# A change to a kernel

A Trainium2 kernel in Tile. Each change is traced through the code before it is run; then its result is given, and at the end why.

## The inputs

From the reference program:

~~~python
D_MODEL = 1024
BATCH = 1
SEQ = 512
DEPTH = 1
SB_HEADS = 8
SB_HEAD_DIM = 64
SB_WIDTH = SB_HEADS * SB_HEAD_DIM
MLA_HEADS = 8
MLA_NOPE_DIM = 64
MLA_ROPE_DIM = 32
MLA_V_DIM = 64
MLA_Q_RANK = 384
MLA_KV_RANK = 256
MLA_QK_DIM = MLA_NOPE_DIM + MLA_ROPE_DIM
MLA_WIDTH = MLA_HEADS * MLA_V_DIM
ROPE_THETA = 10000.0
Q_BLOCK = 128
N_GROUPS = 4
EXPERTS_PER_GROUP = 8
N_EXPERTS = N_GROUPS * EXPERTS_PER_GROUP
TOP_K_IN_GROUP = 2
D_EXPERT = 256
DEEPNORM_ALPHA = (2.0 * DEPTH) ** 0.25
DEEPNORM_BETA = (8.0 * DEPTH) ** -0.25
LN_EPS = 1e-5
RMS_EPS = 1e-6
IN_SPLITS = (SB_WIDTH, SB_WIDTH, SB_WIDTH, MLA_Q_RANK, MLA_KV_RANK, MLA_ROPE_DIM, D_MODEL, D_MODEL)
IN_COLS = sum(IN_SPLITS)
N_MOD = 6
kernel_name = "hybrid_sb_mla_hmoe_deepnorm_adaln"
~~~

The reference program's inputs, by name, type and shape:

~~~text
x: float32 [1, 512, 1024]
c: float32 [1, 1024]
positions: int32 [1, 512]
w_ada: float32 [1, 1024, 6144]
b_ada: float32 [1, 6144]
w_in: float32 [1, 1024, 4256]
mla_q_norm_g: float32 [1, 384]
w_q_up: float32 [1, 384, 768]
mla_kv_norm_g: float32 [1, 256]
w_kv_up: float32 [1, 256, 1024]
w_branch_sb: float32 [1, 512, 1024]
w_branch_mla: float32 [1, 512, 1024]
w_out: float32 [1, 1024, 1024]
ln1_g: float32 [1, 1024]
ln1_b: float32 [1, 1024]
w_router_group: float32 [1, 1024, 4]
b_router_group: float32 [1, 4]
w_router_expert: float32 [1, 1024, 32]
b_router_expert: float32 [1, 32]
w_exp_gate: float32 [1, 32, 1024, 256]
w_exp_up: float32 [1, 32, 1024, 256]
w_exp_down: float32 [1, 32, 256, 1024]
ln2_g: float32 [1, 1024]
ln2_b: float32 [1, 1024]
~~~

## The kernel

This version passes the check below. Parts that the changes do not touch are left out, as marked.

~~~python
import math
from collections import deque
from contextlib import ExitStack
import concourse.bass as bass
import concourse.tile as tile
from concourse import mybir
from concourse.bass import ds
from concourse.bass_types import dram_disjoint_views
from concourse.masks import make_identity
from concourse._compat import with_exitstack
F32 = mybir.dt.float32
F32R = mybir.dt.float32r
BF16 = mybir.dt.bfloat16
I32 = mybir.dt.int32
# ... lines 15 to 17 left out
AX = mybir.AxisListType
PSUM = bass.MemoryType.PSUM
DRAM = bass.MemoryType.DRAM
P = 128
D = 1024
S = 512
NT = S // P
KD = D // P
H = 8
HP = H // 2
NE = 32
DE = 256
CAP = 64
NSLOT = 2 * S
NPAD = NSLOT + 64
NF, NTL = 6, 3
YO = 14 * 192 + 2 * 128 + 8 * 96 + 8 * 64
NOVR = 640
NY = YO + NOVR
# ... lines 37 to 40 left out
ALPHA = 2.0 ** 0.25
# ... lines 42 to 50 left out
def tile_layer(ctx: ExitStack, tc: tile.TileContext, x, c, positions, w_ada, b_ada, w_in, mla_q_norm_g, w_q_up,
# ... lines 52 to 55 left out
    PE, ACT, DVE, POOL, SP = nc.tensor, nc.scalar, nc.vector, nc.gpsimd, nc.sync
    def gran(tag, shape, dtype=F32, name=None):
        return mp.tile([P] + shape, dtype, name=name or tag, tag=tag, bufs=1)
# ... lines 59 to 65 left out
    def tmp(tag, shape, dtype=F32, name=None):
        return mp.tile([P] + shape, dtype, name=name or tag, tag=tag, bufs=2)
# ... lines 68 to 70 left out
    cp = ctx.enter_context(tc.tile_pool(name="cp", bufs=1))
    mp = ctx.enter_context(tc.tile_pool(name="mp", bufs=1))
    dr = ctx.enter_context(tc.tile_pool(name="dr", bufs=1, space=DRAM))
# ... lines 74 to 76 left out
    ident = cp.tile([P, P], F32, name="ident")
# ... lines 78 to 92 left out
    POOL.affine_select(triu, triu, [[1, P]], ALU.is_gt, 0.0, base=0, channel_multiplier=-1)
    onesb = cp.tile([P, P], BF16, name="onesb")
    POOL.memset(onesb, 1.0)
    onesf = cp.tile([P, P], F32, name="onesf")
# ... lines 97 to 106 left out
        u.row = row_
        row_ += P * u.ntl
    units = [pairs[0], pairs[1], pairs[2], quads[0], pairs[3], quads[1], pairs[4], pairs[5], pairs[6], pairs[7], quads[2], quads[3]]
    Ys = dr.tile([2 * S, D], F32, name="Ys")
    Yv = dr.tile([NOVR, D], F32, name="Yv")
    zero = [(y, lo) for y, n in ((Ys, 2 * S), (Yv, NOVR)) for lo in range(0, n, P)]
    def zero_fill(n):
        for y, lo in zero[:n]:
# ... lines 115 to 129 left out
    ps = tc.tile_pool(name="ps", bufs=1, space=PSUM)
    ps_ = ps.__enter__()
    def pt(tag, bufs, name):
        return ps_.tile([P, 512], F32, tag=tag, bufs=bufs, name=name)
# ... lines 134 to 164 left out
    rtx = cp.tile([P, 1280], F32, name="rtx")
# ... lines 166 to 198 left out
        ACT.activation(part(uh, j), px, AF.Identity, bias=sh1c[:, j:j + 1], scale=s1c[:, j:j + 1])
# ... lines 200 to 204 left out
        lo = tmp("wlo", [768], F32R, "w1l")
# ... lines 206 to 215 left out
    class Queue:
# ... lines 217 to 220 left out
        def ahead(self, i, ns=2):
            for n in range(i, min(i + 1 + ns, len(self.items))):
                it = self.items[n]
# ... lines 224 to 226 left out
            for n in range(i, min(i + ns, len(self.items))):
                it = self.items[n]
# ... lines 229 to 427 left out
    def split_kr():
        raw = raws["kr"]
        ext = raw[:, :, P:256]
        for lo, a, n in ((0, 0, 32), (32, 0, 32), (64, 0, 32), (96, 16, 16), (112, 0, 16)):
# ... lines 432 to 443 left out
    for i, key, off, lo, n in ((3, "d3", 0, C_KVD, 256), (4, "d3", P, C_KVD, 256), (0, "d0", 0, C_QD, 256), (1, "d0", P, C_QD, 256), (2, "d2", 0, C_QD + 256, P)):
# ... lines 445 to 453 left out
    with tc.manual_schedule(engines={mybir.EngineType.Activation}):
        fq.until("k3")
        ACT.activation(rtab, ang, AF.Sin, scale=rc[:, 2:3])
# ... lines 457 to 502 left out
    def attention(score, v, oh, ol, npull, lag, before=None):
# ... lines 504 to 523 left out
    def weights_sb(z, W):
        be = tmp("be", [512], F32, "be")
        al = tmp("al", [512], F32, "al")
# ... lines 527 to 649 left out
    def score_mla(h, i):
# ... lines 651 to 654 left out
        st = mp.tile([P, 4], F32, name="st", tag="st", bufs=4)
# ... lines 656 to 677 left out
    gate1, gate2 = gate[:, 0, :], gate[:, 1, :]
# ... lines 679 to 691 left out
    wg = rt2[:, 320:640].rearrange("p (k n) -> p k n", n=40)
# ... lines 693 to 722 left out
    xhd = dr.tile([S, D], F32, name="xhd")
    xnd = dr.tile([S // 2, D], F32, name="xnd")
# ... lines 725 to 746 left out
    stats = {}
    for t in range(NT):
        stats[t] = cp.tile([P, 2, 6], F32, name=f"stats{t}")
# ... lines 750 to 756 left out
        hi, lo = wo[nh, k // 4]
        mh, ml = mixh[:, k, t * P:(t + 1) * P], mixl[t // 2][:, k, (t % 2) * P:(t % 2 + 1) * P]
        for n, (u_, w_) in enumerate(((mh, hi), (ml, hi), (mh, lo))):
# ... lines 760 to 762 left out
    etags = ["B2", "B3", "G3", "G0", "G1", "W0", "raw", "raw", "R4", "R5", "W1", "B0", "Q1", "G2", "B1"]
    NG = len(etags)
    egran = {}
# ... lines 766 to 772 left out
    def gran_tile(i):
        sl = i % NG
        if sl not in egran:
            egran[sl] = (tmp if etags[sl] == "raw" else gran)(etags[sl], [2 * D], F32, f"ex{sl}")
        return egran[sl]
    gval = {}
    def load_gran(i, eng=None):
# ... lines 780 to 782 left out
        sl = i % NG
        gran_tile(i)
        kw = {}
        if eng is not None:
            if ("n", e) not in gval:
                gval["n", e] = SP.value_load(cni[0:1, e:e + 1], min_val=0, max_val=S)
            kw = dict(cond=gval["n", e] > 0)
        if e < NF:
            wsel = lambda w_, k: w_[0, e].rearrange("(p k) f -> p k f", k=k)
        else:
            if ("e", e) not in gval:
                gval["e", e] = SP.value_load(eid[0:1, e:e + 1], min_val=0, max_val=NE - 1)
            er = gval["e", e]
            wsel = lambda w_, k: w_[0][ds(er, 1)].rearrange("a (p k) f -> (a p) k f", k=k)
        if q < 2:
            t = egran[sl].rearrange("p (s k f) -> p s k f", s=2, k=4)
            for s_, w_ in enumerate((w_exp_gate, w_exp_up)):
                SP.dma_start(t[:, s_], wsel(w_, KD)[:, 4 * q:4 * q + 4, :], **kw)
        else:
            t = egran[sl].rearrange("p (k d) -> p k d", k=2)
            SP.dma_start(t, wsel(w_exp_down, 2), **kw)
        ew[e, q] = t
    for nh, kh in ((0, 0), (0, 1), (1, 0), (1, 1)):
        fq.add("wo", load_wo(nh, kh), lambda: 0, lambda w: iter(()))
    fq.until("ymla")
    for nh, kh in ((0, 0), (0, 1)):
        load_wo(nh, kh)() if ("wo", nh, kh) not in raws else None
        split_wo(nh, kh)
    a4 = [pt(t, 2, f"o{n}") for n, t in enumerate(("z", "z", "t", "t"))]
# ... lines 812 to 814 left out
    for k in range(KD):
        if k == 4:
            split_wo(1, 0)
            lng1 = gran("W1", [2, D], F32, "lng1")
# ... lines 819 to 821 left out
            for n, v in enumerate((ln1_g, ln1_b)):
                SP.dma_start(lng1[:, n], v[0].partition_broadcast(P))
            ACT.activation(lng1, lng1, AF.Copy, scale=ALPHA)
# ... lines 825 to 833 left out
    for lo, us in ((0, pairs), (16, quads[0:3]), (28, quads[3:4])):
        POOL.iota(rtab_s[:, lo:lo + len(us) * us[0].nb], [[384, len(us)], [us[0].r, us[0].nb]], base=us[0].row, channel_multiplier=0,
                  allow_small_or_imprecise_dtypes=True)
    iot = cp.tile([P, P], F32, name="iot")
    POOL.iota(iot, [[1, P]], base=0, channel_multiplier=0, allow_small_or_imprecise_dtypes=True)
    pcol = cp.tile([P, 1], F32, name="pcol")
    POOL.iota(pcol, [[0, 1]], base=0, channel_multiplier=1, allow_small_or_imprecise_dtypes=True)
    kc = cp.tile([P, 36], F32, name="kc")
    for o, v in ((kc[:, 0:32], iot[:, 0:32]), (kc[:, 32:33], pcol)):
        POOL.tensor_scalar(o, v, -32768.0, float(NF) * 32768.0, ALU.mult, ALU.add)
        POOL.tensor_scalar(o, o, 0.0, None, ALU.max)
        POOL.tensor_tensor(o, o, v, ALU.subtract)
    POOL.tensor_copy(kc[:, 33:34], pcol)
    pcol1 = kc[:, 32:33]
    tcon = cp.tile([P, 8], F32, name="tcon")
    for t in range(NT):
        POOL.memset(tcon[:, 2 * t:2 * t + 2], float(P * t))
    mv = cp.tile([P, NT, 4], F32, name="mv")
# ... lines 852 to 860 left out
    def norm1(t):
        r = xr[t // 2][:, t % 2, :]
        m = mv[:, t, :]
        DVE.bn_aggr(m[:, 0:2], stats[t])
        ACT.activation(m[:, 2:3], m[:, 1:2], AF.Sqrt, bias=epsr[:, 1:2])
        DVE.reciprocal(m[:, 2:3], m[:, 2:3])
        DVE.scalar_tensor_tensor(m[:, 3:4], m[:, 0:1], -1.0, m[:, 2:3], ALU.mult, ALU.mult)
        DVE.scalar_tensor_tensor(c2, cs0, m[:, 3:4], cs1, ALU.mult, ALU.add)
    def norm1_out(t):
        r = xr[t // 2][:, t % 2, :]
        m = mv[:, t, :]
        v = tmp("wlo", [D], F32, "xh")
        ACT.activation(v.rearrange("p (k q) -> p k q", k=KD), r.rearrange("p (q k) -> p k q", k=KD), AF.Identity,
                       bias=m[:, 3:4], scale=m[:, 2:3])
        POOL.dma_start(xhd[t * P:(t + 1) * P, :], v)
        if t < 2:
            ACT.activation(r, r, AF.Identity, bias=m[:, 3:4], scale=m[:, 2:3])
    def norm1_affine(t):
        r = xr[t // 2][:, t % 2, :]
        for n, op in ((0, ALU.mult), (1, ALU.add)):
            DVE.tensor_tensor(r, r, lng1[:, n], op)
        POOL.dma_start(xnd[t * P:(t + 1) * P, :], r)
    def affine_t(dst, src, tag, name):
        for hh in range(2):
            px = pt(tag, 2, name)
            for k in range(4):
                PE.transpose(px[:, k * P:(k + 1) * P], src[:, (hh * 4 + k) * P:(hh * 4 + k + 1) * P], ident)
            for k in range(4):
                kk = hh * 4 + k
                if hh:
                    ACT.activation(dst(kk), px[:, k * P:(k + 1) * P], AF.Identity, bias=vc[:, 1, kk:kk + 1], scale=vc[:, 0, kk:kk + 1])
                else:
                    DVE.tensor_scalar(dst(kk), px[:, k * P:(k + 1) * P], vc[:, 0, kk:kk + 1], vc[:, 1, kk:kk + 1], ALU.mult, ALU.add)
    vTs, pls = {}, {}
    def route_half(t, hh):
        r = xr[t // 2][:, t % 2, :]
        if hh == 0:
            vTs[t] = tmp("whi", [KD, P], F32, "vT")
            pls[t] = pt("t", 2, "pl")
        px = pt("z", 2, "pu")
        for k in range(4):
            PE.transpose(px[:, k * P:(k + 1) * P], r[:, (hh * 4 + k) * P:(hh * 4 + k + 1) * P], ident)
        pv = px.rearrange("p (k n) -> p k n", k=4)
        DVE.tensor_copy(vTs[t][:, 4 * hh:4 * hh + 2, :], pv[:, 0:2])
        ACT.copy(vTs[t][:, 4 * hh + 2:4 * hh + 4, :], pv[:, 2:4])
        for k in range(4 * hh, 4 * hh + 4):
            PE.matmul(pls[t][:, 0:40], vTs[t][:, k, :], wg[:, k, :], start=(k == 0), stop=(k == KD - 1))
    def route(t):
        L = Lg[:, t, :]
        DVE.scalar_tensor_tensor(L, pls[t][:, 0:40], mv[:, t, 2:3], c2, ALU.mult, ALU.add)
# ... lines 911 to 913 left out
        DVE.tensor_scalar(ixf[:, t, 0:4], iot[:, 0:4], ixf[:, t, 0:1], NEG, ALU.not_equal, ALU.mult)
        el = L[:, 8:40].rearrange("p (g e) -> p g e", g=4)
        DVE.tensor_tensor(el, el, ixf[:, t, 0:4].unsqueeze(2).to_broadcast([P, 4, 8]), ALU.add)
# ... lines 917 to 919 left out
        for j in range(2):
            DVE.tensor_scalar(A[:, t, j, :], iot[:, 0:32], ixf[:, t, j:j + 1], None, ALU.is_equal)
# ... lines 922 to 925 left out
    ah = {t: pt("fil", 2, "oh") for t in range(2)}
# ... lines 927 to 929 left out
    for t in range(NT):
        a = ah[t] if t < 2 else pt("fil", 2, "oh")
# ... lines 932 to 950 left out
    with tc.manual_schedule(engines={mybir.EngineType.Pool}):
        norm1_out(NT - 1)
        POOL.memset(gran_tile(13)[0:1, 0:1], 0.0)
    def count(*ts):
        for t in ts:
# ... lines 956 to 963 left out
    with tc.manual_schedule(engines={mybir.EngineType.DVE}):
# ... lines 965 to 967 left out
        DVE.tensor_tensor(cnt[:, 1, :], cnt[:, 1, :], cnt[:, 0, :], ALU.subtract)
        DVE.tensor_scalar(cnt[:, 1, 2:32], cnt[:, 1, 2:32], cnt[:, 0, 1:2], None, ALU.subtract)
        rk = cp.tile([P, NT, 32], F32, name="rk")
        DVE.tensor_tensor(rk, prk[:, 0:128].rearrange("p (t e) -> p t e", t=NT), cnt[:, 1, :].unsqueeze(1).to_broadcast([P, NT, 32]), ALU.add)
        DVE.tensor_scalar(rk[:, :, 1], prk[:, 0:128].rearrange("p (t e) -> p t e", t=NT)[:, :, 1], -1.0, float(NSLOT - 1), ALU.mult, ALU.add)
        posf = cp.tile([P, NT, 2], F32, name="posf")
        pm_ = ring("w")[:, 0:2 * P].rearrange("p (t j e) -> p t j e", t=NT, j=2)
        DVE.tensor_tensor(pm_, A, rk.unsqueeze(2).to_broadcast([P, NT, 2, 32]), ALU.mult)
        DVE.reduce_sum(posf, pm_, axis=AX.X)
# ... lines 977 to 980 left out
        DVE.tensor_scalar(hlf[:, 0, :], hlf[:, 0, :], MAGIC, None, ALU.subtract)
        DVE.scalar_tensor_tensor(hlf[:, 1, :], hlf[:, 0, :], -float(P), pf8, ALU.mult, ALU.add)
        lo1 = tmp("al", [8, P], BF16, "lo1")
        DVE.tensor_tensor(lo1, iot.unsqueeze(1).to_broadcast([P, 8, P]), hlf[:, 1, :].unsqueeze(2).to_broadcast([P, 8, P]), ALU.is_equal)
        hi1 = cp.tile([P, 8, 3, 8], BF16, name="hi1")
        DVE.tensor_tensor(hi1[:, :, 0, :], iot[:, 0:8].unsqueeze(1).to_broadcast([P, 8, 8]), hlf[:, 0, :].unsqueeze(2).to_broadcast([P, 8, 8]), ALU.is_equal)
        DVE.tensor_scalar(hi1[:, :, 1, :], hi1[:, :, 0, :], pcol, None, ALU.mult)
        DVE.tensor_tensor(hi1[:, :, 2, :], hi1[:, :, 0, :], tcon.unsqueeze(2).to_broadcast([P, 8, 8]), ALU.mult)
# ... lines 989 to 992 left out
        gidx = cp.tile([P, 8], I32, name="gidx")
        gidx_at = DVE.tensor_tensor(gidx, gif[:, 0, :], gif[:, 1, :], ALU.add).ins
    fl = cp.tile([1, 16], I32, name="fl")
    posy = cp.tile([P, NT, 2], F32, name="posy")
    row0 = identb.bitcast(F32)[:, 0:32]
    yo = onesf.rearrange("p (a e) -> p a e", a=4)
    ks = ring("sc")
    k32 = ks[0:32].rearrange("p (a e) -> p a e", e=32)
    row = lambda ap, n: ap.unsqueeze(1).to_broadcast([32, n, 32])
    col = lambda ap, n: ap.unsqueeze(2).to_broadcast([32, n, 32])
    i32 = ident[0:32, 0:32]
    cols = kc[0:32]
    with tc.issue_after(gidx_at), tc.manual_schedule(engines={mybir.EngineType.DVE}):
        DVE.scalar_tensor_tensor(ks[:, 0:32], cnt[:, 0, :], 32.0, kc[:, 0:32], ALU.mult, ALU.add)
        DVE.tensor_tensor(k32[:, 1:3], cnt[0:32], row(i32, 2), ALU.mult)
        DVE.reduce_sum(cols[:, 34:36], k32[:, 1:3], axis=AX.X)
        DVE.tensor_scalar(cols[:, 32:33], cols[:, 34:35], 32.0, cols[:, 32:33], ALU.mult, ALU.add)
        DVE.tensor_scalar(k32[:, 3], k32[:, 0], cols[:, 32:33], None, ALU.is_gt)
        DVE.reduce_sum(cols[:, 0:1], k32[:, 3], axis=AX.X)
        DVE.tensor_scalar(k32[:, 4], iot[0:32, 0:32], cols[:, 0:1], None, ALU.is_equal)
        DVE.tensor_tensor(k32[:, 5:8], row(k32[:, 4], 3), col(cols[:, 33:36], 3), ALU.mult)
        PE.matmul(prk[:, 256:352], onesf[0:32], k32[:, 5:8], start=True, stop=True)
        DVE.tensor_tensor(k32[:, 8], k32[:, 4], rtab_s, ALU.mult)
        DVE.reduce_sum(cols[:, 1:2], k32[:, 8], axis=AX.X)
        DVE.tensor_tensor(k32[:, 8], i32, cols[:, 1:2].to_broadcast([32, 32]), ALU.mult)
        PE.matmul(prk[:, 352:384], onesf[0:32], k32[:, 8], start=True, stop=True)
        by_slot = prk[:, 256:352].rearrange("p (a e) -> p a e", a=3)
        DVE.tensor_copy(cni, by_slot[:, 1])
        DVE.tensor_reduce(fl[:, 0:8], cni[0:1, 0:16].rearrange("p (u b) -> p u b", b=2), AX.X, ALU.max)
        DVE.tensor_reduce(fl[:, 8:12], cni[0:1, 16:32].rearrange("p (u b) -> p u b", b=4), AX.X, ALU.max)
        DVE.tensor_copy(eid, by_slot[:, 0])
        for t in range(NTL):
            for lo, hi, r in ((0, 16, 64), (16, 32, 32)):
                DVE.tensor_scalar(sti[:, t, lo:hi], by_slot[:, 2, lo:hi], float(r * t), float(NSLOT), ALU.add, ALU.min)
        DVE.tensor_copy(row0, prk[:, 352:384])
    def y_rows():
        y2 = gate1[:, 0:512].rearrange("p (a t e) -> p a t e", a=4, t=NT)
        DVE.tensor_scalar(pcol1, pcol, 1.0, None, ALU.add)
        bc = lambda ap: ap.unsqueeze(1).to_broadcast([P, NT, 32])
        rk3, sel_, pm_ = y2[:, 0], y2[:, 1], y2[:, 2:4]
        DVE.tensor_scalar(yo[:, 0, :], cnt[:, 0, :], float(-CAP * NTL), 0.0, ALU.add, ALU.max)
        DVE.tensor_tensor_scan(yo[:, 1, :], yo[:, 0, :], yo[:, 0, :], 0.0, ALU.add, ALU.bypass)
        DVE.tensor_tensor(yo[:, 1, :], yo[:, 1, :], yo[:, 0, :], ALU.subtract)
        DVE.tensor_scalar(yo[:, 1, :], yo[:, 1, :], float(YO - CAP * NTL), None, ALU.add)
        DVE.tensor_scalar(yo[:, 3, :], row0, float(quads[0].row), None, ALU.is_ge)
        DVE.tensor_scalar(yo[:, 2, :], yo[:, 3, :], -32.0, 64.0, ALU.mult, ALU.add)
        DVE.tensor_scalar(yo[:, 3, :], yo[:, 3, :], 32.0, 64.0, ALU.mult, ALU.add)
        DVE.tensor_tensor(rk3, rk, bc(cnt[:, 1, :]), ALU.subtract)
        DVE.tensor_scalar(rk3[:, :, 1], rk[:, :, 1], -1.0, float(NSLOT - 1), ALU.mult, ALU.add)
        DVE.tensor_tensor(sel_, rk3, bc(yo[:, 2, :]), ALU.is_ge)
        DVE.tensor_tensor(pm_[:, 0], rk3, bc(yo[:, 2, :]), ALU.subtract)
        DVE.tensor_tensor(pm_[:, 0], pm_[:, 0], bc(yo[:, 2, :]), ALU.is_ge)
        DVE.tensor_tensor(pm_[:, 0], pm_[:, 0], sel_, ALU.add)
        DVE.tensor_tensor(pm_[:, 0], pm_[:, 0], bc(yo[:, 3, :]), ALU.mult)
        DVE.tensor_tensor(yo[:, 3, :], row0, yo[:, 1, :], ALU.subtract)
        DVE.tensor_tensor(pm_[:, 0], pm_[:, 0], bc(yo[:, 3, :]), ALU.add)
        DVE.tensor_scalar(sel_, rk3, float(CAP * NTL), None, ALU.is_lt)
        DVE.tensor_tensor(sel_, sel_, pm_[:, 0], ALU.mult)
        DVE.tensor_tensor(rk3, rk3, bc(yo[:, 1, :]), ALU.add)
        DVE.tensor_tensor(rk3, rk3, sel_, ALU.add)
        for j in range(2):
            DVE.tensor_tensor(pm_[:, j], A[:, :, j, :], rk3, ALU.mult)
            DVE.reduce_sum(posy[:, :, j], pm_[:, j], axis=AX.X)
    yix = msk_mla.bitcast(I32)[:, 0:NYT]
    yhl = msk_mla.bitcast(F32)[:, 40:56].rearrange("p (a n) -> p a n", a=2)
    trow = msk_mla.bitcast(F32)[:, 56:64]
    def y_index():
        p8 = posy.rearrange("p t j -> p (t j)")
        POOL.iota(trow.rearrange("p (t j) -> p t j", j=2), [[P, NT], [S, 2]], base=0, channel_multiplier=0, allow_small_or_imprecise_dtypes=True)
        DVE.tensor_scalar(yhl[:, 0, :], p8, 1.0 / P, -0.49609375, ALU.mult, ALU.add)
        DVE.tensor_scalar(yhl[:, 0, :], yhl[:, 0, :], MAGIC, None, ALU.add)
        DVE.tensor_scalar(yhl[:, 0, :], yhl[:, 0, :], MAGIC, None, ALU.subtract)
        DVE.scalar_tensor_tensor(yhl[:, 1, :], yhl[:, 0, :], -float(P), p8, ALU.mult, ALU.add)
        lo = gate1[:, 512:1024].bitcast(BF16).rearrange("p (n m) -> p n m", n=8)
        DVE.tensor_tensor(lo, iot.unsqueeze(1).to_broadcast([P, 8, P]), yhl[:, 1, :].unsqueeze(2).to_broadcast([P, 8, P]), ALU.is_equal)
        hi = gate1[:, 0:8 * NYT].bitcast(BF16).rearrange("p (n a c) -> p n a c", n=8, a=2)
        DVE.tensor_tensor(hi[:, :, 1, :], iot[:, 0:NYT].unsqueeze(1).to_broadcast([P, 8, NYT]), yhl[:, 0, :].unsqueeze(2).to_broadcast([P, 8, NYT]), ALU.is_equal)
        DVE.tensor_scalar(hi[:, :, 0, :], hi[:, :, 1, :], pcol1, None, ALU.mult)
        DVE.tensor_tensor(hi[:, :, 1, :], hi[:, :, 1, :], trow.unsqueeze(2).to_broadcast([P, 8, NYT]), ALU.mult)
        return lo, hi
    def y_index_out(lo, hi):
# ... lines 1074 to 1077 left out
        yf = gate1[:, 320:320 + 2 * NYT].rearrange("p (a n) -> p a n", a=2)
        DVE.tensor_scalar(yf[:, 0], px3[:, 0], 0.5, float(4 * NY), ALU.is_lt, ALU.mult)
        DVE.scalar_tensor_tensor(yf[:, 1], px3[:, 0], -1.0, yf[:, 0], ALU.add, ALU.add)
        DVE.tensor_tensor(yix, px3[:, 1], yf[:, 1], ALU.add)
    XAB = [gran(t, [4, NPAD], F32, f"X{t}") for t in ("RA", "RB")]
    for t in XAB:
        POOL.memset(t[:, :, NSLOT:NPAD], 0.0)
    xgs = {}
    def gather(*ns):
        for n in ns:
            xgs[n] = tmp("wlo" if n > 3 else "whi", [D], F32, "xg")
            POOL.indirect_dma_start(out=xgs[n], out_offset=None, in_=xhd[:, :],
                                    in_offset=bass.IndirectOffsetOnAxis(ap=gidx[:, n:n + 1], axis=0),
                                    bounds_check=S - 1, oob_is_err=False)
    def gathered(tags, *ns):
        for n in ns:
            affine_t(lambda k: XAB[k // 4][:, k % 4, n * P:(n + 1) * P], xgs[n], tags[n % len(tags)], "pxg")
    wt = cp.tile([P, NT, 7], F32, name="wt")
    eg = cp.tile([P, NT, 4], F32, name="eg")
    def combine_weights():
        DVE.tensor_tensor(eg, Lg[:, :, 0:4], gm[:, :, 0:1].to_broadcast([P, NT, 4]), ALU.subtract)
        ACT.activation(eg, eg, AF.Exp)
        DVE.reduce_sum(wt[:, :, 0], eg, axis=AX.X)
        DVE.tensor_tensor(wt[:, :, 1], em[:, :, 1], em[:, :, 0], ALU.subtract)
# ... lines 1102 to 1104 left out
        DVE.reciprocal(wt[:, :, 5], wt[:, :, 4])
        DVE.tensor_tensor(wt[:, :, 6], wt[:, :, 5], wt[:, :, 2], ALU.mult)
    w12 = (wt[:, :, 5], wt[:, :, 6])
    NOV, TOV, OV0 = 12, 5, CAP * NTL
    NB = 32 * TOV
    ov = cp.tile([P, NOV, 4], F32, name="ov")
    ovi = cp.tile([1, NOV, 2], I32, name="ovi")
    ovn = cp.tile([1, 1], I32, name="ovn")
    pq = posf[:, 0, :]
    with tc.issue_after(gidx_at):
        DVE.tensor_scalar(pq[:, 0:1], pcol, -2.0, float(CAP - 1), ALU.mult, ALU.add)
        DVE.memset(pq[:, 1:2], 1.0)
    ovt = gate1[:, 0:5 * 32 * TOV].rearrange("p (a e k) -> p a e k", a=5, e=32)
    def overflow_list():
        over = ovt
        for k in range(TOV):
            lim = float(OV0 + CAP * k)
            DVE.tensor_scalar(over[:, 0, :, k], cnt[:, 0, :], lim, None, ALU.is_gt)
            DVE.tensor_scalar(over[:, 2, :, k], cnt[:, 1, :], lim, None, ALU.add)
            DVE.memset(over[:, 2, 1, k:k + 1], float(NSLOT - CAP) - lim)
            DVE.tensor_scalar(over[:, 3, :, k], cnt[:, 0, :], lim, None, ALU.subtract)
            DVE.tensor_scalar(over[:, 4, :, k], yo[:, 1, :], lim - YO, None, ALU.add)
        has = over[:, 0].rearrange("p e k -> p (e k)")
        at = over[:, 1].rearrange("p e k -> p (e k)")
        DVE.tensor_tensor_scan(at, has, has, 0.0, ALU.add, ALU.bypass)
        DVE.tensor_copy(ovn, at[0:1, NB - 1:NB])
        DVE.tensor_tensor(at, at, has, ALU.mult)
    def overflow_item(j):
        over = ovt
        mp_ = tmp("al", [2, 32, TOV], F32, "mp_")
        mm, pr = mp_[:, 0], mp_[:, 1]
        DVE.tensor_scalar(mm, over[:, 1], float(j + 1), None, ALU.is_equal)
        for q, v in enumerate((iot[:, 0:32].unsqueeze(2).to_broadcast([P, 32, TOV]), over[:, 2], over[:, 3], over[:, 4])):
            DVE.tensor_tensor(pr, mm, v, ALU.mult)
            DVE.reduce_sum(ov[:, j, q:q + 1], pr, axis=AX.XY)
    MS = {mybir.EngineType.Pool, mybir.EngineType.SP, mybir.EngineType.PE}
    pgu, phT, py1 = [None] * 3, None, []
    xT, hs, hT, ys = {}, {}, {}, {}
    def xcopy(n, t):
        if n >= len(units) or t >= units[n].ntl:
            return
        u = units[n]
        if n == 0:
            xt = (rings["w"][0], rtx[:, 0:1024], rings["sc"][0])[t]
            xt = (xt.rearrange("p a n -> p (a n)") if t != 1 else xt).rearrange("p (k r) -> p k r", k=KD)
            for b in range(2):
                lo = NSLOT - (t + 1) * u.r if b else t * u.r
                for hh in range(2):
                    o, i = xt[:, 4 * hh:4 * hh + 4, u.r * b:u.r * (b + 1)], XAB[hh][:, :, lo:lo + u.r]
                    (ACT.copy if hh else DVE.tensor_copy)(o, i[:, :, ::-1] if b else i)
            xT[u, t] = xt
            return
        xt = tmp("wlo" if t else "whi", [KD, P], F32, f"xT{t}")
        eng = ACT if t else DVE
        for b, e in enumerate(u.es):
            o = eng.value_load(sti[0:1, t, e:e + 1], min_val=0, max_val=NSLOT)
            for hh in range(2):
                (ACT.copy if eng is ACT else eng.tensor_copy)(xt[:, 4 * hh:4 * hh + 4, u.r * b:u.r * (b + 1)], XAB[hh][:, :, ds(o, u.r)])
        xT[u, t] = xt
    def gate_up(u, t, ps_t, ks=range(KD)):
        for k in ks:
            for b, e in enumerate(u.es):
                rows = slice(u.r * b, u.r * (b + 1))
                PE.matmul(ps_t[rows, :], xT[u, t][:, k, rows], ew[e, k // 4][:, :, k % 4, :], start=(k == 0), stop=(k == KD - 1))
    def act_h(u, t, ps_t):
        if t >= u.ntl:
            return
        if t < 2:
            hs[u, t] = tmp("al", [2, DE], F32, "sl")
        sl = hs[u, min(t, 1)][:, t // 2, :]
        ACT.activation(sl, ps_t[:, 0:DE], AF.Silu)
        DVE.tensor_tensor(sl, ps_t[:, DE:2 * DE], sl, ALU.mult)
    def h_tr(u, t):
        o = 256 if t == 1 else 0
        h = hs[u, min(t, 1)][:, t // 2, :].rearrange("p (q k) -> p k q", k=2)
        for k in range(2):
            PE.transpose(phT[:, o + k * P:o + (k + 1) * P], h[:, k, :], ident)
    def h_copy(u, t):
        if t >= u.ntl:
            return
        o = 256 if t == 1 else 0
        if t < 2:
            hT[u, t] = tmp("be", [2, 2, P], F32, "hT")
        DVE.tensor_copy(hT[u, min(t, 1)][:, t // 2], phT[:, o:o + 256].rearrange("p (k n) -> p k n", k=2))
    def down(u, t, pys, nhs=(0, 1)):
        for nh in nhs:
            for k in range(2):
                for b, e in enumerate(u.es):
                    rows = slice(u.r * b, u.r * (b + 1))
                    PE.matmul(pys[nh][rows, :], hT[u, min(t, 1)][:, t // 2, k, rows],
                              ew[e, 2][:, k, nh * 512:(nh + 1) * 512], start=(k == 0), stop=(k == 1))
    yb = [rings["w"][0].rearrange("p a n -> p (a n)"), rings["sc"][0].rearrange("p a n -> p (a n)"), rtx[:, 0:1024]]
    def y_evac(u, t, pys):
        if t < u.ntl:
            y = yb[t]
            for nh in range(2):
                cols_ = slice(nh * 512, (nh + 1) * 512)
                DVE.tensor_tensor(y[:, cols_], pys[nh], gate2[:, cols_], ALU.mult)
    Yt = dram_disjoint_views(Ys, NYT)
    def scatter(y, c):
        POOL.indirect_dma_start(out=Yt[c][:, :], out_offset=bass.IndirectOffsetOnAxis(ap=yix[:, c:c + 1], axis=0), in_=y, in_offset=None,
                                bounds_check=2 * S - 1, oob_is_err=False)
    def y_store(u, ts):
        for t in ts:
            if t < u.ntl:
                scatter(yb[t], u.row // P + t)
    def tiles(u, f, run, t=1):
        if t < u.ntl:
            with tc.If(f > u.r * t):
                run(t)
# ... lines 1215 to 1259 stand in the diff
            combine_weights()
        ACT.activation(warm, warm, AF.Silu)
        gather(0, 7, 1, 6)
        gathered("tz", 0, 7)
        xcopy(0, 0)
        ps0 = pt("fil", 2, "pgu0")
        gate_up(units[0], 0, ps0, range(2))
        gather(2, 5)
        gathered("tz", 1, 6)
        load_after(14)
        gather(3, 4)
        xcopy(0, 1)
        xcopy(0, 2)
        gate_up(units[0], 0, ps0, range(2, 5))
        pgu[1:3] = pt("av", 1, "pgu1"), pt("fil", 2, "pgu2")
        phT = pt("m", 1, "phT")
        for t in (pgu[1], pgu[2], phT):
            DVE.memset(t, 0.0)
        gathered("tz", 2, 5)
        gate_up(units[0], 0, ps0, range(5, KD))
        act_h(units[0], 0, ps0)
        fs = {}
        def more_tiles(n, q=(0, 1)):
            u = units[n]
            if u.ntl > 1:
                if n not in fs:
                    fs[n] = PE.value_load(fl[0:1, u.fl:u.fl + 1], min_val=0, max_val=S)
                tiles(u, fs[n], lambda t: gate_up(u, t, pgu[t], range(4 * q[0], 4 * q[-1] + 4)))
            for i in range(q[0] * u.nb, (q[-1] + 1) * u.nb):
# ... lines 1289 to 1291 left out
                act_h(u, 2, pgu[2])
        more_tiles(0)
        gathered("tz", 3)
        h_tr(units[0], 0)
        h_copy(units[0], 0)
        gathered("tz", 4)
        py1 = [pt("t", 2, f"py1_{n}") for n in range(2)]
        for t in range(3):
            xcopy(1, t)
        for t in py1:
            DVE.memset(t, 0.0)
        start.__exit__(None, None, None)
        for n, u in enumerate(units):
            more = n + 1 < len(units)
            un = units[n + 1] if more else None
            pipe = n > 0 and more and u.nb == 2 and un.nb == 2
            if pipe:
                ps0 = pt("fil", 2, "pgu0")
                gate_up(un, 0, ps0, range(4))
                h_tr(u, 0)
                h_copy(u, 0)
                gate_up(un, 0, ps0, range(4, KD))
                act_h(un, 0, ps0)
            if n not in fs:
                more_tiles(n)
            f = fs.get(n)
            if not more:
                last = tc.manual_schedule(engines={mybir.EngineType.DVE, mybir.EngineType.Activation})
                last.__enter__()
# ... lines 1321 to 1337 stand in the diff
            h_copy(u, 1)
            h_copy(u, 2)
            down(u, 0, py0, (1,))
            y_evac(u, 0, py0)
            if more and n:
                y_store(u, (0,))
            tiles(u, f, lambda t: down(u, t, py1 if t == 1 else pgu[1:3]))
            y_evac(u, 1, py1)
            y_evac(u, 2, pgu[1:3])
            if n == 0:
                y_rows()
                lohi = y_index()
            if n == 1:
                overflow_list()
            if 2 <= n < 2 + NOV // 2:
                overflow_item(2 * n - 4)
                overflow_item(2 * n - 3)
            for i in range(u.nb):
# ... lines 1356 to 1369 stand in the diff
                    more_tiles(1)
                    y_index_out(*lohi)
# ... lines 1372 to 1383 stand in the diff
            e.tensor_tensor(rs[t].rearrange("p (q k) -> p q k", k=KD), xv[:, t % 2, :].rearrange("p (k q) -> p q k", k=KD),
# ... lines 1385 to 1437 stand in the diff
        for t in range(NT):
            gt = gran(etags[10 + t], [2, D], F32, f"gt{t}")
            for j in range(2):
                SP.dma_start(gt[:, j, :], Ys[j * S + t * P:j * S + (t + 1) * P, :])
            gts.append(gt)
# ... lines 1443 to 1521 stand in the diff
        "w_router_expert", "b_router_expert", "w_exp_gate", "w_exp_up", "w_exp_down", "ln2_g", "ln2_b"]
def rope_constants():
    import numpy as np
    inv = (1.0 / (10000.0 ** (np.arange(0, 32, 2, dtype=np.float32) / np.float32(32.0)))).astype(np.float32)
    r = np.zeros((P, 4), np.float32)
    for p in range(P):
        r[p, 0] = inv[p % 16]
        r[p, 1] = 0.0 if p >= 96 else math.pi / 2
        r[p, 2] = -1.0 if 96 <= p < 112 else 1.0
        r[p, 3] = 0.0 if p >= 96 else 0.25
    return r
_OUTS = [((1, 512, 1024), "float32")]
def kernel(**inputs):
    import numpy as _np
    import concourse.bacc as _bacc
    from concourse.bass_utils import run_bass_kernel_spmd as _run
    nc = _bacc.Bacc("TRN2", target_bir_lowering=False, num_devices=1)
    arrays, args = {}, []
    for name in _INS + ["rope_const"]:
        a = rope_constants() if name == "rope_const" else _np.ascontiguousarray(inputs[name])
        arrays[f"in_{name}_dram"] = a
        args.append(nc.dram_tensor(f"in_{name}_dram", a.shape, mybir.dt.from_np(a.dtype), kind="ExternalInput").ap())
    for i, (shape, dtype) in enumerate(_OUTS):
        dt = mybir.dt.from_np(_np.dtype(dtype))
        args.append(nc.dram_tensor(f"out_{i}_dram", shape, dt, kind="ExternalOutput").ap())
    with tile.TileContext(nc) as tc:
        tile_layer(tc, *args)
    r = _run(nc, [arrays], core_ids=[0])
    got = tuple(r.results[0][f"out_{i}_dram"] for i in range(len(_OUTS)))
    return got[0]
~~~

## The check

Each version is built for the chip and then run in the instruction-level simulator with its race detector on. The run must end, and the outputs must be finite and agree with the reference within bounds. A version can fail by a data race, a semaphore race, a deadlock, NaN or inf, wrong values, a read of memory that it has not written, or a refusal by the build. The simulator fills memory that was never written with NaN and refuses most reads of bytes that still belong to an earlier tile. Tile gives a tile its slot at its first write; tiles of one tag take their slots in the order in which the code first writes them, while other ready work may be reordered; a deadlock over slots is found when the kernel is built.

## Change 1, to the kernel above

~~~diff
--- before.py
+++ after.py
@@ -1215,45 +1215,91 @@
                 tiles(u, f, run, t + 1)
     lng1, xv, *axr = (egran[i].rearrange("p (a d) -> p a d", a=2) for i in (6, 8, 7, 9))
     lng2 = [rtx[:, 0:D], None]
-    lrow, pick = [], cp.tile([36, 4], F32R, name="pick")
+    lr16 = rtx[0:16, 1024:1280]
+    acol = cp.tile([16, 1], F32, name="acol")
     def norm_rows():
-        raw = tmp("wlo", [D], F32, "lraw")
-        DVE.memset(raw[0:36], 0.0)
-        for lo in (0, 32):
-            for i, v in enumerate((ln2_g, ln2_b, ln1_g, ln1_b)):
-                POOL.dma_start(raw[lo + i:lo + i + 1], v)
-        lrow.append(raw)
-    def split_rows():
-        raw = lrow[0]
-        lrow[0] = tmp("wlo", [D], F32R, "lrow")
-        DVE.tensor_copy(lrow[0][0:36], raw[0:36])
-        DVE.tensor_tensor(lrow[0][32:36], raw[32:36], lrow[0][32:36].bitcast(F32), ALU.subtract)
-        DVE.tensor_tensor(pick, ident[0:36, 0:4], ident[0:36, 32:36], ALU.add)
+        for i, v in enumerate((ln2_g, ln2_b, ln1_g, ln1_b)):
+            SP.dma_start(lr16[4 * i:4 * i + 4], v[0].rearrange("(c n) -> c n", c=4))
+    def scale_rows():
+        DVE.reduce_sum(acol, ident[0:16, 8:16], axis=AX.X)
+        DVE.tensor_scalar(acol, acol, ALPHA - 1.0, 1.0, ALU.mult, ALU.add)
+        DVE.tensor_scalar(lr16, lr16, acol, None, ALU.mult)
     selw = gate1.rearrange("p (a t n) -> p a t n", a=2, t=NT)
-    def select_rows():
+    def select_rows(a):
         u, one = units[-1], rk.rearrange("p t e -> p (t e)")
-        POOL.tensor_scalar(onesf, iot, float(u.row), None, ALU.add)
-        for a in range(u.ntl):
-            if a:
-                POOL.tensor_scalar(onesf, onesf, float(P), None, ALU.add)
+        if a < u.ntl:
+            POOL.tensor_scalar(onesf, iot if a == 0 else onesf, float(u.row if a == 0 else P), None, ALU.add)
             for t in range(NT):
                 POOL.tensor_scalar(selw[:, a, t], onesf, posy[:, t, 0:1], w12[0][:, t:t + 1], ALU.is_equal, ALU.mult)
                 POOL.tensor_scalar(one, onesf, posy[:, t, 1:2], w12[1][:, t:t + 1], ALU.is_equal, ALU.mult)
                 POOL.tensor_tensor(selw[:, a, t], selw[:, a, t], one, ALU.add)
+    sel_ = []
+    dg = gate1.rearrange("p (t j n) -> p t j n", t=NT, j=2)
     def select_tr():
+        sel_.append(tmp("wlo", [2, NT, P], F32, "sely"))
         for a in range(units[-1].ntl):
             pse = pt("z", 2, "pse")
             for t in range(NT):
                 PE.transpose(pse[:, t * P:(t + 1) * P], selw[:, a, t], ident)
-            ACT.copy(sel_y[:, a].rearrange("p t n -> p (t n)"), pse)
-    sel_y = egran[1][:, D:2 * D].rearrange("p (a t n) -> p a t n", a=2, t=NT)
-    dg = egran[1][:, 0:D].rearrange("p (t j n) -> p t j n", t=NT, j=2)
-    def broadcast(v, dst, scale):
+            ACT.copy(sel_[0][:, a].rearrange("p t n -> p (t n)"), pse)
+    def diagonals():
+        for t in range(NT):
+            for j in range(2):
+                DVE.tensor_scalar(dg[:, t, j, :], ident, w12[j][:, t:t + 1], None, ALU.mult)
+    def broadcast(v, dst):
         for h in range(2):
             pb = pt("z", 2, "pb")
-            PE.matmul(pb, pick[:, v:v + 1].to_broadcast([36, P]), lrow[0][0:36, h * 512:(h + 1) * 512], start=True, stop=True)
-            ACT.activation(dst[:, h * 512:(h + 1) * 512], pb, AF.Copy, scale=scale)
-    with tc.manual_schedule(engines=MS):
+            for q in range(2):
+                r = 4 * v + 2 * h + q
+                PE.matmul(pb[:, q * 256:(q + 1) * 256], ident[0:16, r:r + 1].to_broadcast([16, P]), lr16, start=True, stop=True)
+            ACT.copy(dst[:, h * 512:(h + 1) * 512], pb)
+    def overflow():
+        total = nc.values_load(ovn[0:1, 0:1], min_val=0, max_val=NOV)
+        with tc.If(total > 0):
+            with tc.For_i(0, total) as it:
+                oe = SP.value_load(ovi[0:1, ds(it, 1), 0], min_val=0, max_val=NE - 1)
+                orow = POOL.value_load(ovi[0:1, ds(it, 1), 1], min_val=0, max_val=NSLOT)
+                wg, wu = (egran[i].rearrange("p (k f) -> p k f", k=KD) for i in (6, 7))
+                wd = egran[8].rearrange("p (k d) -> p k d", k=2)
+                for t, w_, n in ((wg, w_exp_gate, KD), (wu, w_exp_up, KD), (wd, w_exp_down, 2)):
+                    SP.dma_start(t, w_[0][ds(oe, 1)].rearrange("a (p k) f -> (a p) k f", k=n))
+                xt = tmp("al", [KD, 64], F32, "xto")
+                for hh in range(2):
+                    POOL.tensor_copy(xt[:, 4 * hh:4 * hh + 4, :], XAB[hh][:, :, ds(orow, 64)])
+                oix = mp.tile([P, 4], F32, name="oix", tag="st", bufs=4)
+                oii = mp.tile([P, 1], I32, name="oii", tag="st", bufs=4)
+                DVE.tensor_scalar(oix[:, 0:1], pq[:, 1:2], ov[:, ds(it, 1), 0], None, ALU.is_equal)
+                DVE.scalar_tensor_tensor(oix[:, 3:4], pq[:, 0:1], oix[:, 0:1], pcol, ALU.mult, ALU.add)
+                DVE.tensor_scalar(oix[:, 0:1], oix[:, 3:4], ov[:, ds(it, 1), 2], None, ALU.is_lt)
+                DVE.tensor_scalar(oix[:, 1:2], oix[:, 3:4], ov[:, ds(it, 1), 3], float(-4 * NY), ALU.add, ALU.add)
+                DVE.tensor_tensor(oix[:, 2:3], oix[:, 1:2], oix[:, 0:1], ALU.mult)
+                DVE.tensor_scalar(oii, oix[:, 2:3], float(4 * NY), None, ALU.add)
+                pg = pt("fil", 2, "pgo")
+                for n, w_ in enumerate((wg, wu)):
+                    for k in range(KD):
+                        PE.matmul(pg[0:64, n * DE:(n + 1) * DE], xt[:, k, :], w_[:, k, :], start=(k == 0), stop=(k == KD - 1))
+                sl = tmp("al", [2, DE], F32, "slo")
+                ACT.activation(sl[0:64, 0, :], pg[0:64, 0:DE], AF.Silu)
+                DVE.tensor_tensor(sl[0:64, 1, :], pg[0:64, DE:2 * DE], sl[0:64, 0, :], ALU.mult)
+                ph = pt("fil", 2, "pho")
+                for k in range(2):
+                    PE.transpose(ph[:, k * 64:(k + 1) * 64], sl[0:64, 1, :].rearrange("p (q k) -> p k q", k=2)[:, k, :], ident[0:64, 0:64])
+                hto = tmp("be", [2, 64], F32, "hto")
+                DVE.tensor_copy(hto, ph[:, 0:P].rearrange("p (k n) -> p k n", k=2))
+                yo = yb[0]
+                for nh in range(2):
+                    py = pt("m", 1, "pyo")
+                    for k in range(2):
+                        PE.matmul(py[0:64, :], hto[:, k, :], wd[:, k, nh * 512:(nh + 1) * 512], start=(k == 0), stop=(k == 1))
+                    DVE.tensor_tensor(yo[0:64, nh * 512:(nh + 1) * 512], py[0:64], gate2[0:64, nh * 512:(nh + 1) * 512], ALU.mult)
+                POOL.indirect_dma_start(out=Yv[:, :], out_offset=bass.IndirectOffsetOnAxis(ap=oii[0:64], axis=0), in_=yo[0:64], in_offset=None,
+                                        bounds_check=NOVR - 1, oob_is_err=False)
+            for i in range(NOVR // P):
+                yo = yb[1]
+                SP.dma_start(yo, Yv[i * P:(i + 1) * P, :])
+                scatter(yo, YO // P + i)
+    with ExitStack() as order:
+        order.enter_context(tc.manual_schedule(engines=MS))
         start = tc.manual_schedule(engines={mybir.EngineType.DVE, mybir.EngineType.Activation})
         start.__enter__()
         with tc.issue_after(gidx_at):
@@ -1321,17 +1367,16 @@
             if n > 0 and not pipe:
                 h_tr(u, 0)
                 h_copy(u, 0)
-            if n == len(units) - 1:
-                for t in range(NT):
-                    for j in range(2):
-                        DVE.tensor_scalar(dg[:, t, j, :], ident, w12[j][:, t:t + 1], None, ALU.mult)
-                select_tr()
             xcopy(n + 2, 0)
-            if n == len(units) - 2:
-                split_rows()
             if n > 0:
                 xcopy(n + 1, 1)
                 xcopy(n + 1, 2)
+            if n == len(units) - 2:
+                select_tr()
+                lng2[1] = tmp("whi", [D], F32, "lng2")
+                broadcast(0, lng2[0])
+                broadcast(1, lng2[1])
+                diagonals()
             py0 = [pt("z", 2, f"py0_{n}") for n in range(2)]
             down(u, 0, py0, (0,))
             tiles(u, f, lambda t: h_tr(u, t))
@@ -1356,14 +1401,18 @@
                 load_gran(u.g0 + 2 * u.nb + NG + i, SP)
             if more and n:
                 y_store(u, (1, 2))
+            if n == len(units) - 2:
+                order.close()
+                overflow()
+                order.enter_context(tc.manual_schedule(engines=MS))
+                SP.dma_start(axr[0], xnd.rearrange("(t p) d -> p t d", p=P))
+                SP.dma_start(xv, xhd[256:512, :].rearrange("(t p) d -> p t d", p=P))
             if more and not pipe:
                 ps0 = pt("fil", 2, "pgu0")
+                gate_up(un, 0, ps0, range(4))
                 if n == len(units) - 2:
-                    lng2[1] = tmp("whi", [D], F32, "lng2")
-                for k in range(4):
-                    gate_up(un, 0, ps0, (k,))
-                    if n == len(units) - 2:
-                        broadcast(k, (lng2[0], lng2[1], lng1[:, 0], lng1[:, 1])[k], 1.0 if k < 2 else ALPHA)
+                    for v in range(2):
+                        broadcast(2 + v, lng1[:, v])
                 gate_up(un, 0, ps0, range(4, KD))
                 act_h(un, 0, ps0)
                 if n == 0:
@@ -1372,12 +1421,11 @@
                     y_store(u, (0, 1, 2))
             if n == 2 + NOV // 2:
                 DVE.tensor_copy(ovi, ov[0:1, :, 0:2])
-            if n == len(units) - 2:
-                SP.dma_start(axr[0], xnd.rearrange("(t p) d -> p t d", p=P))
-                SP.dma_start(xv, xhd[256:512, :].rearrange("(t p) d -> p t d", p=P))
-            if n == 3 + NOV // 2:
+            if n == 1:
                 norm_rows()
-                select_rows()
+                scale_rows()
+            if 2 + NOV // 2 <= n < 4 + NOV // 2:
+                select_rows(n - 2 - NOV // 2)
         hc = [slice(h * 512, (h + 1) * 512) for h in range(2)]
         rs = [axr[t // 2][:, t % 2, :] for t in range(NT)]
         def scaled(e, t):
@@ -1385,53 +1433,7 @@
                             lng1[:, 0].rearrange("p (q k) -> p q k", k=KD), ALU.mult)
             for h in (1, 0):
                 e.tensor_tensor(rs[t][:, hc[h]], rs[t][:, hc[h]], lng1[:, 1, hc[h]], ALU.add)
-        scaled(DVE, 2)
         last.__exit__(None, None, None)
-    total = nc.values_load(ovn[0:1, 0:1], min_val=0, max_val=NOV)
-    with tc.If(total > 0):
-        with tc.For_i(0, total) as it:
-            oe = SP.value_load(ovi[0:1, ds(it, 1), 0], min_val=0, max_val=NE - 1)
-            orow = POOL.value_load(ovi[0:1, ds(it, 1), 1], min_val=0, max_val=NSLOT)
-            wg = gran(etags[2], [KD, DE], F32, "wgo")
-            wu = gran(etags[3], [KD, DE], F32, "wuo")
-            wd = gran(etags[4], [2, D], F32, "wdo")
-            for t, w_, n in ((wg, w_exp_gate, KD), (wu, w_exp_up, KD), (wd, w_exp_down, 2)):
-                SP.dma_start(t, w_[0][ds(oe, 1)].rearrange("a (p k) f -> (a p) k f", k=n))
-            xt = tmp("whi", [KD, 64], F32, "xto")
-            for hh in range(2):
-                POOL.tensor_copy(xt[:, 4 * hh:4 * hh + 4, :], XAB[hh][:, :, ds(orow, 64)])
-            oix = mp.tile([P, 4], F32, name="oix", tag="st", bufs=4)
-            oii = mp.tile([P, 1], I32, name="oii", tag="st", bufs=4)
-            DVE.tensor_scalar(oix[:, 0:1], pq[:, 1:2], ov[:, ds(it, 1), 0], None, ALU.is_equal)
-            DVE.scalar_tensor_tensor(oix[:, 3:4], pq[:, 0:1], oix[:, 0:1], pcol, ALU.mult, ALU.add)
-            DVE.tensor_scalar(oix[:, 0:1], oix[:, 3:4], ov[:, ds(it, 1), 2], None, ALU.is_lt)
-            DVE.tensor_scalar(oix[:, 1:2], oix[:, 3:4], ov[:, ds(it, 1), 3], float(-4 * NY), ALU.add, ALU.add)
-            DVE.tensor_tensor(oix[:, 2:3], oix[:, 1:2], oix[:, 0:1], ALU.mult)
-            DVE.tensor_scalar(oii, oix[:, 2:3], float(4 * NY), None, ALU.add)
-            pg = pt("fil", 2, "pgo")
-            for n, w_ in enumerate((wg, wu)):
-                for k in range(KD):
-                    PE.matmul(pg[0:64, n * DE:(n + 1) * DE], xt[:, k, :], w_[:, k, :], start=(k == 0), stop=(k == KD - 1))
-            sl = tmp("al", [2, DE], F32, "slo")
-            ACT.activation(sl[0:64, 0, :], pg[0:64, 0:DE], AF.Silu)
-            DVE.tensor_tensor(sl[0:64, 1, :], pg[0:64, DE:2 * DE], sl[0:64, 0, :], ALU.mult)
-            ph = pt("fil", 2, "pho")
-            for k in range(2):
-                PE.transpose(ph[:, k * 64:(k + 1) * 64], sl[0:64, 1, :].rearrange("p (q k) -> p k q", k=2)[:, k, :], ident[0:64, 0:64])
-            hto = tmp("be", [2, 64], F32, "hto")
-            DVE.tensor_copy(hto, ph[:, 0:P].rearrange("p (k n) -> p k n", k=2))
-            yo = tmp("wlo", [D], F32, "yo")
-            for nh in range(2):
-                py = pt("m", 1, "pyo")
-                for k in range(2):
-                    PE.matmul(py[0:64, :], hto[:, k, :], wd[:, k, nh * 512:(nh + 1) * 512], start=(k == 0), stop=(k == 1))
-                DVE.tensor_tensor(yo[0:64, nh * 512:(nh + 1) * 512], py[0:64], gate2[0:64, nh * 512:(nh + 1) * 512], ALU.mult)
-            POOL.indirect_dma_start(out=Yv[:, :], out_offset=bass.IndirectOffsetOnAxis(ap=oii[0:64], axis=0), in_=yo[0:64], in_offset=None,
-                                    bounds_check=NOVR - 1, oob_is_err=False)
-        for i in range(NOVR // P):
-            yo = tmp("wlo", [D], F32, "yv")
-            SP.dma_start(yo, Yv[i * P:(i + 1) * P, :])
-            scatter(yo, YO // P + i)
     ALL = MS | {mybir.EngineType.DVE, mybir.EngineType.Activation}
     with tc.manual_schedule(engines=ALL):
         gts = []
@@ -1443,79 +1445,74 @@
         ACT.activation(warm, dg[0:1, 0, 0, 0:1], AF.Sqrt, scale=0.0)
         sums = {(t, h): pt(b, n, "sums") for h, bs in ((0, (("fil", 2), ("fil", 2), ("m", 1), ("t", 2))),
                                                        (1, (("av", 1), ("z", 2), ("z", 2), ("t", 2)))) for t, (b, n) in enumerate(bs)}
+        for t in (2, 3):
+            scaled(POOL, t)
+        def add_x(t):
+            PE.matmul(sums[t, 1], ident, rs[t][:, hc[1]], start=True, stop=False)
         def add_sel(t, h, a=0):
-            PE.matmul(sums[t, h], sel_y[:, a, t], yb[a][:, hc[h]], start=(h == 0 and a == 0), stop=(h == 0))
-        def add_sel1(h, ts=range(NT)):
-            tiles(units[-1], fs[len(units) - 1], lambda a: [add_sel(t, h, a) for t in ts])
+            PE.matmul(sums[t, h], sel_[0][:, a, t], yb[a][:, hc[h]], start=(h == 0 and a == 0), stop=(h == 0))
+        def add_sel1(t):
+            tiles(units[-1], fs[len(units) - 1], lambda a: [add_sel(t, h, a) for h in range(2)])
+        def add_dg(t):
+            for j in range(2):
+                PE.matmul(sums[t, 1], dg[:, t, j, :], gts[t][:, j, hc[1]], start=False, stop=(j == 1))
+        def base(t):
+            DVE.tensor_tensor(sums[t, 0], rs[t][:, hc[0]], sums[t, 0], ALU.add)
         def add_y(t, j):
-            for h in range(2):
-                if h:
-                    PE.matmul(sums[t, h], dg[:, t, j, :], gts[t][:, j, hc[h]], start=False, stop=(j == 1))
-                else:
-                    o = rs[t][:, hc[h]]
-                    DVE.scalar_tensor_tensor(o, gts[t][:, j, hc[h]], w12[j][:, t:t + 1], o, ALU.mult, ALU.add)
-        def src(t, h):
-            return sums[t, h] if h else rs[t][:, hc[h]]
+            DVE.scalar_tensor_tensor(sums[t, 0], gts[t][:, j, hc[0]], w12[j][:, t:t + 1], sums[t, 0], ALU.mult, ALU.add)
         def moments(t):
             for h in range(2):
-                DVE.bn_stats(stats[t][:, h, :], src(t, h))
+                DVE.bn_stats(stats[t][:, h, :], sums[t, h])
             DVE.bn_aggr(mv[:, t, 0:2], stats[t])
             ACT.activation(mv[:, t, 2:3], mv[:, t, 1:2], AF.Sqrt, bias=epsr[:, 1:2])
         def scales(t):
             m = mv[:, t, :]
             DVE.reciprocal(m[:, 2:3], m[:, 2:3])
             DVE.scalar_tensor_tensor(m[:, 3:4], m[:, 0:1], -1.0, m[:, 2:3], ALU.mult, ALU.mult)
-        def normed(t, h):
-            ACT.activation(rs[t][:, hc[h]], src(t, h), AF.Identity, bias=mv[:, t, 3:4], scale=mv[:, t, 2:3])
-        def gain(e, t, h):
-            o = rs[t][:, hc[h]]
-            e.tensor_tensor(o, o, lng2[0][:, hc[h]], ALU.mult)
+        def normed(t, h, o):
+            ACT.activation(o, sums[t, h], AF.Identity, bias=mv[:, t, 3:4], scale=mv[:, t, 2:3])
+        def gain(e, t, h, i):
+            e.tensor_tensor(rs[t][:, hc[h]], i, lng2[0][:, hc[h]], ALU.mult)
         def shift(e, t, h):
             o = rs[t][:, hc[h]]
             e.tensor_tensor(o, o, lng2[1][:, hc[h]], ALU.add)
-        scaled(POOL, NT - 1)
-        def add_x(t):
-            PE.matmul(sums[t, 1], ident, rs[t][:, hc[1]], start=True, stop=False)
         add_x(0)
-        add_x(1)
         for t in range(NT):
             add_sel(t, 0)
-        add_sel1(0)
-        def base(t):
-            if t > 1:
+            if t:
                 add_x(t)
             add_sel(t, 1)
-            DVE.tensor_tensor(rs[t][:, hc[0]], rs[t][:, hc[0]], sums[t, 0], ALU.add)
-        for t in range(2):
-            base(t)
-            add_sel1(1, (t,))
+            add_sel1(t)
+            add_dg(t)
+        base(0)
         for t in range(NT):
-            for j in range(2):
-                add_y(t, j)
-            if t + 2 < NT:
-                base(t + 2)
-                add_sel1(1, (t + 2,))
+            add_y(t, 0)
+            if t:
+                scales(t - 1)
+                normed(t - 1, 0, sums[t - 1, 0])
+                dve1 = t == NT - 1
+                normed(t - 1, 1, sums[t - 1, 1] if dve1 else rs[t - 1][:, hc[1]])
+            add_y(t, 1)
+            if t + 1 < NT:
+                base(t + 1)
             moments(t)
             if t:
-                gain(DVE, t - 1, 0)
-                gain(POOL, t - 1, 1)
+                gain(DVE, t - 1, 0, sums[t - 1, 0])
+                if dve1:
+                    gain(DVE, t - 1, 1, sums[t - 1, 1])
+                else:
+                    gain(POOL, t - 1, 1, rs[t - 1][:, hc[1]])
                 for h in range(2):
                     shift(POOL, t - 1, h)
                 SP.dma_start(out[0][(t - 1) * P:t * P, :], rs[t - 1])
-            if t < NT - 1:
-                scales(t)
-                for h in range(2):
-                    normed(t, h)
         t = NT - 1
-        o = rs[t][:, hc[0]]
-        DVE.scalar_tensor_tensor(o, o, mv[:, t, 0:1], lng2[0][:, hc[0]], ALU.subtract, ALU.mult)
-        scales(t)
-        normed(t, 1)
-        DVE.scalar_tensor_tensor(o, o, mv[:, t, 2:3], lng2[1][:, hc[0]], ALU.mult, ALU.add)
-        SP.dma_start(out[0][t * P:, hc[0]], o)
-        gain(DVE, t, 1)
-        shift(DVE, t, 1)
-        SP.dma_start(out[0][t * P:, hc[1]], rs[t][:, hc[1]])
+        for h in range(2):
+            o = rs[t][:, hc[h]]
+            DVE.scalar_tensor_tensor(o, sums[t, h], mv[:, t, 0:1], lng2[0][:, hc[h]], ALU.subtract, ALU.mult)
+            if h == 0:
+                DVE.reciprocal(mv[:, t, 2:3], mv[:, t, 2:3])
+            DVE.scalar_tensor_tensor(o, o, mv[:, t, 2:3], lng2[1][:, hc[h]], ALU.mult, ALU.add)
+            SP.dma_start(out[0][t * P:, hc[h]], o)
     ps.__exit__(None, None, None)
 _INS = ["x", "c", "positions", "w_ada", "b_ada", "w_in", "mla_q_norm_g", "w_q_up", "mla_kv_norm_g", "w_kv_up",
         "w_branch_sb", "w_branch_mla", "w_out", "ln1_g", "ln1_b", "w_router_group", "b_router_group",
~~~

### Trace

**Step 1. The hunks in order.**
- 1215: `lr16 = rtx[0:16, 1024:1280]` and `acol` replace `lrow` and `pick`. `norm_rows` uses SP DMAs and `scale_rows` uses DVE.
- 1215: `select_rows(a)` does one tile per call. `sel_` moves to tag "wlo" and `dg` to `gate1`. `broadcast` becomes two K=16 matmuls per bank, tag "z".
- 1215: the overflow loop becomes `overflow()`. Its weights go to `egran[6..8]`, `xto` to "al", and `yo` to `yb[0]`/`yb[1]`. PSUM tags are "fil" and "m". `order` holds the manual schedule.
- 1321: `select_tr`, two broadcasts and `diagonals` move to n = 10.
- 1356: `overflow()` runs at n = 10, before the last unit's `gate_up`. The `axr[0]` and `xv` loads follow it, then broadcasts 2 and 3.
- 1372: `norm_rows`/`scale_rows` run at n = 1, `select_rows` at n = 8 and 9.
- 1385: `scaled(DVE, 2)` and the old overflow block go.
- 1443: the tail keeps half 0 in PSUM `sums[t, 0]`.

**Step 2. Do the row constants come out right?** `lr16[4 * i:4 * i + 4]` receives vector i in four chunks of 256. `r = 4 * v + 2 * h + q` picks chunk 2h+q, whose columns start at h·512 + q·256, as written. `reduce_sum(acol, ident[0:16, 8:16])` gives 1 on partitions 8 to 15, which are ln1_g and ln1_b. Those rows are scaled by ALPHA, the others by 1. Both matmuls of a bank set `start=True`, but neither accumulates. The PSUM page says that flag clears bits and not data, so the first half survives. Whether anything unseen still reads `rtx[:, 1024:1280]` after n = 1 lies in left-out lines.

**Step 3. Does `gate1` hold the right thing at each time?** `ovt` covers columns 0:800 and is last read by `overflow_item` at n = 7 (`2 <= n < 8`). `select_rows(0)` writes `selw[:, 0]` at n = 8 and `select_rows(1)` writes `selw[:, 1]` at n = 9, with `onesf` going from row to row+128. `select_tr` at n = 10 reads both, and only then does `diagonals()` overwrite `gate1` with `dg`. The order of the code gives Tile the write-after-read edges. `onesf` doubles as the outer `yo`, whose last reader is `overflow_list` at n = 1. Clean.

**Step 4. Are granule slots 6, 7 and 8 free at n = 10?** There are 96 granules over 15 slots. Unit 10 has granules 72 to 83, in slots 12, 13, 14 and 0 to 8. Its q = 2 granules 80 to 83 sit in slots 5 to 8 and are read by `down(u, ...)`. Those calls are traced before `overflow()`. Unit 11 has 84 to 95, in slots 9 to 14 and 0 to 5. Slots 6 to 8 are not reloaded, and 2·D equals KD·DE = 2048. After the loop, `axr[0]`, `xv` and `lng1` overwrite slots 7, 8 and 6. This holds.

**Step 5. Do the SBUF tags with two slots turn over?**
- "wlo": xT[10,1] is last read in `more_tiles(10)` at the head of n = 10. Then `xcopy(n + 1, 1)` takes a slot for xT[11,1], and `sel_` takes the one of xT[10,1].
- "whi": xT[11,0] and `lng2`; xT[10,0] was consumed at n = 9.
- "al": hs[10,0] and hs[10,1] are read by `h_tr` before `overflow()`. `xto` and `slo` take their slots, and hs[11,0] comes afterwards.
- "be": hT[10,·] is read by `down` before `hto`.

None of these asks for a slot whose holder is needed later.

**Step 6. Do the PSUM tags turn over in the moved block?** "fil" has two slots. `pgu[2]` holds one, and it is touched only for t = 2. The sum `YO = 14 * 192 + 2 * 128 + 8 * 96 + 8 * 64` gives three tiles to seven pairs and two quads, and two tiles to one pair and two quads. The printed lines do not show which units these are; the constants suggest pairs[7], quads[2] and quads[3], which puts the last use of `pgu[2]` at n = 8. The other slot, ps0 of unit 10, is emptied by `act_h` at n = 9. So `pgo` and `pho` can be had on that reading.

**Step 7. And "m", which has one slot?** The holder is set once, before the unit loop: `phT = pt("m", 1, "phT")`. No printed line of the loop assigns `phT` again. `h_tr` writes it, `PE.transpose(phT[:, o + k * P:...], h[:, k, :], ident)`, and `h_copy` reads it, both through the enclosing name.

The moved block asks for the same slot: `py = pt("m", 1, "pyo")`, first written by `PE.matmul(py[0:64, :], hto[:, k, :], ...)`. By position, `overflow()` is called under `if n == len(units) - 2`, so n = 10. At n = 11, `pipe` is false because `more` is false, so `if n > 0 and not pipe:` runs `h_tr(u, 0)` and `h_copy(u, 0)`. These use `phT` again, and the tile-1 `h_tr`/`h_copy` follow.

**Step 8. Can the slot be given up in between?** A tile's release depends on all its accessors. The accessors of `phT` include the transposes and copies of unit 11, so `phT` cannot be released before them. The first write of `pyo` cannot get its slot before that release.

The other direction closes the cycle. The `If` with the loop is one discrete unit traced at n = 10. Unit 11's `h_tr` needs hs[11,0], taken by `act_h(un, 0, ps0)` after `overflow()`. That is tag "al", whose earlier tiles in code order are `xto` and `slo` inside the block. So unit 11's transposes wait on the block, and the block waits on unit 11's transposes.

Could the transposes be moved ahead of the block? The order of "al" forbids it. Does a zero `total` at run time help? No, because slots are assigned when the kernel is built. In the old code the block followed the unit loop, after the last use of `phT`, so the same tag was then free.

**Step 9. Remaining places.** The contexts nest correctly: `start` is closed long before `order.close()`, `order` is re-entered at n = 10, and `last` opens at n = 11 and exits first. In the tail, `sums[t, 0]` is written by `add_sel` (and by `add_sel1` for a = 1) before `base(t)` adds into it. `STT` and `tensor_tensor` there each have at most one PSUM tensor input. `gain` reads `sums` on DVE only, and POOL reads only SBUF. No second fault stands out.

**Step 10. Weighing.** Steps 7 and 8 give a cycle on every schedule: the single "m" slot belongs to `phT` until unit 11, while `pyo` is needed before unit 11 can proceed. It should be met when the kernel is built, before any value exists. The forecast is a slot deadlock.

Verdict before the run: it deadlocks (chance of passing: 4 in 100).

### Result

The version deadlocked.

~~~text
DeadlockException: Deadlock detected!
Tile pyo_7525 (needed by I-7455, BassTileConditionalBlock from kernel.py::1258) is waiting for a slot of tag 'm' of pool 'ps' (bufs=1); all of that tag's slots are held by phT_4092.
If the tiles on a line above must be live at the same time, raise bufs= for their tag or give some of them another tag.
  line 1544, in kernel: with tile.TileContext(nc) as tc:
~~~

## Trying a fix

Steps 7 and 8 found it: `pyo_7525`, wanted inside the conditional block I-7455, waits for the only "m" slot, which `phT_4092` keeps for unit 11. The repair gives `pyo` tag "z", whose two slots unit 10's `py0` has left after `y_evac(u, 0, py0)`.

~~~diff
--- before.py
+++ after.py
@@ -1289,5 +1289,5 @@
                 yo = yb[0]
                 for nh in range(2):
-                    py = pt("m", 1, "pyo")
+                    py = pt("z", 2, "pyo")
                     for k in range(2):
                         PE.matmul(py[0:64, :], hto[:, k, :], wd[:, k, nh * 512:(nh + 1) * 512], start=(k == 0), stop=(k == 1))
~~~

`pse`, the first `pb` tiles and `py0_10` are read before the block; the later `pb` tiles and `py0_11` come after it. So "z" has no holder that needs the block's result, and `phT` keeps its zeros and its bank. The PSUM total does not grow. A second deadlock in the moved block, or a left-out reader of `rtx[:, 1024:1280]`, may still show, though the other tags recount cleanly. Chance of passing: 82 in 100.

The patched version passed the check.

The run confirms that `pyo` on "z" builds and passes the check; the patched version was not run on a chip. The patch cures the fault for the check and keeps the moved block whole. It adds no order between the block and unit 11's `phT`, and the code shows nothing that it gives up. Another place to mend is a fresh `phT` after `overflow()`, with its `memset` repeated for the conditional tile.

## Why change 1 failed

The deciding rule, from the Tile rules and the message together, is that a slot waits for its holder's last accessor, wherever the holder was first written. In the kernel before the change the block stood after the unit loop, past the last use of `phT`; that order protected the same `pyo` line.

On a chip. The build stops while the instructions are being ordered, so no program exists and nothing reaches a chip.

The trace in hindsight. Steps 7 and 8 decided it, and the message confirms the pair that they named.

Step 1 is wrong in one detail: the two broadcasts do not move to n = 10. The old code already ran all four there, between the last unit's `gate_up` calls; change 1 only puts the first two earlier within n = 10. The conclusion is unaffected.

Step 5 holds: at n = 9, `gate_up(un, 0, ...)` reads xT[10,0], and `xcopy(n + 2, 0)` takes xT[11,0].

Step 6 guessed from `YO` which units have three tiles. Its words "The printed lines do not show which units these are" are too strong: the printed `POOL.iota(rtab_s...)` steps the rows by 384, three tiles of 128, over `pairs` and over `quads[0:3]`, and sets `quads[3]` apart, which supports the guess. The patched version leaves `pgo` and `pho` on "fil" and passes, so that tag's slots could be had.

Left-out readers of `rtx` stay open in step 2; the patched version's pass suggests no fault there.

To carry over. When a block that takes a slot of a tag is moved ahead of uses of the tiles that hold all of that tag's slots, find each holder's last accessor and check that as many holders as the block needs slots of that tag, at least one, can be released without waiting for the moved block. With one buffer there is only one such holder.
